# A change to a kernel

A Trainium2 kernel in raw Bass. Each change is traced through the code before it is run; then its result is given, and at the end why.

## The inputs

From the reference program:

~~~python
D_MODEL = 1024
BATCH = 1
SEQ = 512
DEPTH = 1
CHUNK = 64
Q_BLOCK = 128
HEAD_DIM = 64
N_DIFF_HEADS = 4
N_SB_HEADS = 8
DIFF_WIDTH = N_DIFF_HEADS * 2 * HEAD_DIM
SB_WIDTH = N_SB_HEADS * HEAD_DIM
MIX_WIDTH = DIFF_WIDTH + SB_WIDTH
IN_WIDTH = 3 * MIX_WIDTH
D_FF = 4 * D_MODEL
ROPE_THETA = 10000.0
NORM_EPS = 1e-6
N_MOD = 6
DEPTH_2 = 2
N_MIXERS = 2
EXPAND = 2
D_INNER = EXPAND * D_MODEL
CONV_WIDTH = 31
CONV_IN_PROJ = 3 * D_INNER
RET_HEADS = 4
RET_QK_DIM = D_MODEL // RET_HEADS
RET_V_DIM = D_INNER // RET_HEADS
RET_IN_PROJ = 2 * RET_HEADS * RET_QK_DIM + 2 * D_INNER
CHUNK_2 = 128
ROPE_BASE = 10000.0
EPS = 1e-6
N_CONV_LAYERS = (DEPTH_2 + 1) // 2
N_RET_LAYERS = DEPTH_2 // 2
_first_inputs = second_inputs
_narrow_inputs = second_inputs
M_HEADS = 8
M_DQK = 64
M_DV = 128
M_QK = M_HEADS * M_DQK
M_V = M_HEADS * M_DV
M_CONV = 4
S_HEADDIM = 64
S_INNER = D_MODEL
S_HEADS = S_INNER // S_HEADDIM
S_GROUPS = 4
S_STATE = 128
S_CONV = 4
D_FF_3 = 2752
FFN_CONV = 3
def setup_inputs(seed=0):
    out = dict(first_inputs(seed))
    for name, value in second_inputs(seed + 1).items():
        if name != "x":
            out[name + "_2"] = value
    for name, value in third_inputs(seed + 2).items():
        if name != "x":
            out[name + "_3"] = value
    return out
def setup_inputs(seed=0):
    import zlib
    import numpy as np
    out = dict(_drawn_inputs(seed))
    spreads = {}
    factors = {'mix_norm_g': 3.235, 'lambda_q1': 5.858, 'lambda_k2': 8.0, 'diff_subln_g': 4.43}
    for name, (base, spread) in spreads.items():
        noise = np.random.default_rng([zlib.crc32(name.encode()), seed]).standard_normal(out[name].shape)
        drawn = base * np.exp(spread * noise) if base else spread * noise
        out[name] = __import__('jax').numpy.asarray(drawn.astype(out[name].dtype))
    for name, factor in factors.items():
        out[name] = (out[name] * factor).astype(out[name].dtype)
    return out
~~~

## The kernel

This version passes the check below. Parts that the changes do not touch are left out, as marked.

~~~python
import math
from contextlib import ExitStack, contextmanager
import concourse.bass as bass
import numpy as np
from concourse import mybir
F32 = mybir.dt.float32
F32R = mybir.dt.float32r
I32 = mybir.dt.int32
ALU = mybir.AluOpType
ACT = mybir.ActivationFunctionType
AX_X = mybir.AxisListType.X
ds = bass.ds
P = 128
S = 512
NB = S // P
D = 1024
KC = D // P
TW = 256
# ... lines 19 to 71 left out
    for _ in range(3):
# ... lines 73 to 81 left out
def col(st, name, c, rows=P):
# ... lines 83 to 85 left out
def sems(nc, ctx, prefix, names):
    taken = {s.num for s in FINISHED}
    made = []
    for n in names.split():
        s = ctx.enter_context(nc.semaphore(f"{prefix}_{n}"))
        while s.num in taken:
            s = ctx.enter_context(nc.semaphore(f"{prefix}_{n}_instead_of_{s.num}"))
        made.append(s)
    CURRENT.extend(made)
    SEMS_OF.setdefault(id(ctx), []).extend(made)
    return made
class Part:
    def __init__(self, ctx):
        self.ctx, self.programs, self.inner = ctx, {}, []
# ... lines 100 to 109 left out
def meeting(nc, name):
    ctx = ExitStack()
    met, = sems(nc, ctx, name, "met")
    part = Part(ctx)
    def meet(e):
        e.drain().then_inc(met, 1)
        e.wait_ge(met, 3)
    def follow(e):
        e.wait_ge(met, 3)
    part.tensor(meet)
    part.scalar(meet)
    part.vector(meet)
    part.follow = follow
    return part
def zeroing(steps, passed=None):
    part = Part(ExitStack())
    done = [s for step in steps if isinstance(step, Part) for s in SEMS_OF.get(id(step.ctx), [])]
    @part.sync
    def _(sp):
        if passed:
            sp.wait_ge(*passed)
        for s in done:
            sp.sem_clear(s)
# ... lines 133 to 137 left out
    for n, part in enumerate(parts):
        before = meeting(nc, f"{name}{n}")
# ... lines 140 to 148 left out
        def _(sp):
            for s in FINISHED:
                sp.sem_clear(s)
        for part in parts:
# ... lines 153 to 156 left out
    for part in parts:
# ... lines 158 to 161 left out
def load_parts(nc, st, t):
    ctx = ExitStack()
# ... lines 164 to 170 left out
    moves, r, st.col0 = [], 0, {}
# ... lines 172 to 174 left out
        st.col0[name] = r
# ... lines 176 to 211 left out
    part, behind_norm, beside_weights, columns, lam_part = (Part(c) for c in (ctx, *(ExitStack() for _ in range(4))))
    part.c_act = c_act
    part.first_turned = turned, 1
    @part.sync
    def _(sp):
        sp.dma_start(xt, t["x"][0].rearrange("(b p) n -> p b n", p=P)).then_inc(x_in, 16)
# ... lines 218 to 233 left out
    def _(act):
        for dst, src in other_moves[AT_ONCE:AT_ONCE + BEHIND_NORM]:
            act.dma_start(dst, src).then_inc(rows_in, 16)
# ... lines 237 to 247 left out
        for half in range(2):
# ... lines 249 to 252 left out
    def _(act):
        act.wait_ge(lam_done, 1)
        act.activation(st.small[:, 2:4], st.small[:, 0:2], ACT.Exp).then_inc(lam_done, 1)
    @part.gpsimd
    def _(pool):
        pool.memset(rows.rearrange("p s n -> p (s n)"), 0.0).then_inc(cleared, 1)
    @part.tensor
    def _(pe):
        pe.wait_ge(squares_in, 16)
        pe.wait_ge(x_in, 16)
        for c in range(KC):
            if c >= 4:
                pe.wait_ge(x_out, c - 3)
            for b in range(NB):
                mm = pe.transpose(st.PS[:, c % 4, b * P:(b + 1) * P], xt[:, b, c * P:(c + 1) * P], st.ident)
            mm.then_inc(xt_turned, 1)
        pe.wait_ge(first_rows_in, 16 * len(first_moves))
        pe.transpose(st.PS[:, 7, 0:P], rows[:, 0, :], st.ident).then_inc(turned, 1)
    @part.vector
    def _(dve):
        for e, c in st.eps.items():
            ins = dve.memset(c, e)
        ins.then_inc(params_out, 1)
    @columns.tensor
    def _(pe):
        pe.wait_ge(rows_in, 16 * len(other_moves))
        for s in range(1, 8):
            mm = pe.transpose(st.PS[:, 4 + (s - 1) // 4, (s - 1) % 4 * P:(s - 1) % 4 * P + used[s]],
                              rows[0:used[s], s, :], st.ident[0:used[s], 0:used[s]])
        mm.then_inc(turned, 1)
    @columns.scalar
    def _(act):
        act.wait_ge(turned, 2)
        act.activation(st.params[:, P:5 * P], st.PS[:, 4, :], ACT.Copy)
        act.activation(st.params[:, 5 * P:n_rows], st.PS[:, 5, 0:tail_rows], ACT.Copy).then_inc(params_out, 1)
# ... lines 288 to 302 left out
    part.eps_in = params_out, 1
    return part, behind_norm, beside_weights, columns, lam_part
def modulation_parts(nc, st, t, c_act, first_turned, norm_sum):
    ctx = ExitStack()
# ... lines 307 to 309 left out
    landed = sems(nc, ctx, "ada", " ".join(f"landed{s}" for s in range(N)))
    free = sems(nc, ctx, "ada", " ".join(f"free{s}" for s in range(N)))
    asked, added, by_pe, later_added, later_summed = sems(
# ... lines 313 to 321 left out
    part, rest, later_v = (Part(c) for c in (ctx, ExitStack(), ExitStack()))
# ... lines 323 to 328 left out
    def _(sp):
        for n in range(first):
            load(sp, SLOT(n % N), n % N, n // N, n * TW)
        sp.wait_ge(free[0], rounds + 1)
# ... lines 333 to 339 left out
    def _(pool):
        for s in range(N):
            pool.nop().then_inc(free[s], 1)
# ... lines 343 to 377 left out
    def _(dve):
        dve.wait_ge(c_act, 1)
        for k, n in enumerate(by_dve):
            dve.wait_ge(landed[n % N], 16 * (n // N) + 16)
            accumulate(dve, SLOT(n % N), sums[:, 2 * k, :], sums[:, 2 * k + 1, :])
            dve.drain().then_inc(added, 1)
            dve.sem_inc(free[n % N], 1)
# ... lines 385 to 392 left out
    def _(dve):
        dve.wait_ge(*first_turned)
        dve.tensor_copy(st.params[:, 0:P], st.PS[:, 7, 0:P])
        dve.wait_ge(by_pe, 1)
        dve.drain()
        bias_and_gain(dve, 0, 2 * KC, 0, "mix_norm_g")
    @later_v.vector
    def _(dve):
        dve.drain()
        with dve.Fori(0, later // N) as i:
            for s in range(N):
                dve.wait_ge(landed[s], i * 16 + 16 * (rounds + 1))
                even = later_sums[:, ds(i * N + s, 1), :]
                accumulate(dve, LATER_SLOT(s)[:, :, :], even.rearrange("p a n -> p (a n)"), odd_sum)
                dve.drain().then_inc(free[s], 1)
                dve.tensor_tensor(even.rearrange("p a n -> p (a n)"), even.rearrange("p a n -> p (a n)"), odd_sum, ALU.add)
                dve.drain().then_inc(later_added, 1)
# ... lines 410 to 412 left out
        def _(pe):
            pe.wait_ge(later_added, n1)
            for n in range(n0, n1):
                for b in range(2):
                    mm = pe.matmul(st.PS[:, 6, 2 * (first + n) + b:2 * (first + n) + b + 1],
                                   later_sums[:, n, b * P:(b + 1) * P], st.ones[:, 0:1], start=True, stop=True)
            mm.then_inc(later_summed, 1)
# ... lines 420 to 424 left out
    def _(dve):
        dve.wait_ge(later_summed, len(later_pe))
        bias_and_gain(dve, 2 * KC, 6 * KC, 1, "ffn_norm_g")
    part.second_slot_free = second_slot_free
    first_slot_read = free[0], rounds + 1 + later // N
    return part, rest, load_later, later_v, later_pe, later_end, first_slot_read
def norm_part(nc, st, name, src, width, eps, gain, shift=None, out=None, split=None, centre=False,
              silu=False, times=None, tmp=None, scratch=None, src_ready=None, banks=(4, 5), banks_free=None):
    ctx = ExitStack()
    n = len(src)
    squared, added, rstd_in, scaled = sems(nc, ctx, name, "squared added rstd scaled")
    total, centred = sems(nc, ctx, name, "total centred") if centre else [None, None]
    silued, timed = sems(nc, ctx, name, "silued timed") if silu else [None] * 2
    hi_in, lo_in = sems(nc, ctx, name, "hi lo") if split else [None, None]
    scratch = st.spare[:, 0:6, :] if scratch is None else scratch
# ... lines 440 to 445 left out
    part = Part(ctx)
    part.out_ready = lambda c: (scaled, c + 1)
    part.ready = lambda k: (lo_in, k + 1)
    @part.tensor
    def _(pe):
        if banks_free:
            pe.wait_ge(*banks_free())
        if centre:
            for c in range(n):
                pe.wait_ge(*src_ready(c))
# ... lines 456 to 461 left out
    def _(act):
        act.drain()
        for c in range(n):
            if centre:
                act.wait_ge(centred, c + 1)
            elif src_ready:
                act.wait_ge(*src_ready(c))
# ... lines 469 to 475 left out
        def hi(c):
            if times:
                act.wait_ge(timed, c + 1)
            if shift and not silu and not out:
                act.activation(split[0][c], y[c], ACT.Identity, bias=shift[c]).then_inc(hi_in, 1)
            else:
                act.activation(split[0][c], y[c], ACT.Copy).then_inc(hi_in, 1)
        LAG = 3 if silu else 0
        for c in range(n + LAG):
            if c < n and (silu or split or shift_after):
                act.wait_ge(scaled, c + 1)
                if silu:
                    act.activation(y[c], y[c], ACT.Silu, bias=shift[c]).then_inc(silued, 1)
# ... lines 489 to 494 left out
    def _(dve):
# ... lines 496 to 504 left out
        def lo(c):
            dve.wait_ge(hi_in, c + 1)
            dve.scalar_tensor_tensor(split[1][c], y[c], shift[c] if b_folded else 0.0,
                                     split[0][c].bitcast(F32), ALU.add, ALU.subtract).then_inc(lo_in, 1)
        MULT, LO = 2, (5 if times else 3)
        dve.drain()
        for c in range(n + LO):
            if c < n:
                dve.scalar_tensor_tensor(y[c], src[c], gain[c], rstd, ALU.mult, ALU.mult).then_inc(scaled, 1)
# ... lines 514 to 519 left out
def first_norm_parts(nc, st, src, eps, gain, shift, hi, lo, tmp, scratch, eps_in):
    ctx = ExitStack()
    squared, added, rstd_in, scaled, hi_in, lo_in = sems(nc, ctx, "n1", "squared added rstd scaled hi lo")
    sums, apply = Part(ctx), Part(ExitStack())
    SUMSQ, rstd = st.PS[:, 5, :], scratch[:, 5, :]
    def norm_sum(pe, c):
        pe.wait_ge(squared, c + 1)
        pe.matmul(SUMSQ, st.ones, scratch[:, c % 4, :], start=(c == 0), stop=(c == KC - 1)).then_inc(added, 1)
    @sums.scalar
    def _(act):
        act.drain()
        for c in range(KC):
            if c >= 4:
                act.wait_ge(added, c - 3)
            act.activation(scratch[:, c % 4, :], src[c], ACT.Square).then_inc(squared, 1)
# ... lines 535 to 538 left out
        act.activation(rstd, scratch[:, 0, :], ACT.Exp, scale=-0.5).then_inc(rstd_in, 1)
    @apply.scalar
    def _(act):
        for c in range(KC):
            act.wait_ge(scaled, c + 1)
            act.activation(hi[c], tmp[c], ACT.Identity, bias=shift[c]).then_inc(hi_in, 1)
    @apply.vector
    def _(dve):
        def low(c):
            dve.wait_ge(hi_in, c + 1)
# ... lines 549 to 552 left out
        for c in range(KC + 2):
            if c < KC:
                dve.scalar_tensor_tensor(tmp[c], src[c], gain[c], rstd, ALU.mult, ALU.mult).then_inc(scaled, 1)
# ... lines 556 to 558 left out
class EarlyNorm:
    def __init__(self, nc, st, name, src_seg, eps, gain, split, shift=None, inner=None, scratch=19):
        self.nc, self.st, self.src, self.eps, self.gain, self.split = nc, st, src_seg, eps, gain, split
        self.shift, self.inner = shift, inner
        self.ctx = ExitStack()
        (self.raw_hi, self.raw_lo, self.squared, self.added, self.total, self.rstd_in, self.made, self.hi_in,
         self.lo_in) = sems(
# ... lines 566 to 568 left out
        if inner:
            self.mixed, self.gained, self.rescaled = sems(nc, self.ctx, name, "mixed gained rescaled")
        A = st.A
# ... lines 572 to 581 left out
        src_seg.after = self.after_tile
        self.part = Part(self.ctx)
# ... lines 584 to 593 left out
    def scalar(self, act):
        st, X = self.st, self.st.X
        def squares(c):
            act.wait_ge(*self.src.result_ready(c))
# ... lines 598 to 605 left out
        def raw(c):
            act.activation(self.RH[c], X[:, c, :], ACT.Copy, scale=self.gain[c]).then_inc(self.raw_hi, 1)
# ... lines 608 to 627 left out
        for c in range(8):
            act.wait_ge(self.made, c + 1)
            y = st.PS[:, 4 + c % 2, :]
            if self.shift:
                act.activation(self.split[0][c], y, ACT.Identity, bias=self.shift[c]).then_inc(self.hi_in, 1)
            else:
                act.activation(self.split[0][c], y, ACT.Copy).then_inc(self.hi_in, 1)
        for c in range(8 * bool(self.inner)):
            act.activation(X[:, c, :], X[:, c, :], ACT.Copy, scale=self.inner[3][c]).then_inc(self.gained, 1)
    def raw_low(self, dve, c):
        dve.wait_ge(self.raw_hi, c + 1)
        dve.scalar_tensor_tensor(self.RL[c], self.st.X[:, c, :], self.gain[c], self.RH[c].bitcast(F32),
# ... lines 640 to 651 left out
    def vector(self, dve):
        st, X = self.st, self.st.X
# ... lines 654 to 656 left out
        if self.inner:
# ... lines 658 to 662 left out
            dve.scalar_tensor_tensor(self.acc[0], self.sq[1][0], self.eps, self.sums[0],
                                     ALU.mult, ALU.add).then_inc(self.mixed, 1)
        dve.wait_ge(self.rstd_in, 1)
        def low(c):
            dve.wait_ge(self.hi_in, c + 1)
            dve.scalar_tensor_tensor(self.split[1][c], st.PS[:, 4 + c % 2, :], self.shift[c] if self.shift else 0.0,
                                     self.split[0][c].bitcast(F32), ALU.add, ALU.subtract).then_inc(self.lo_in, 1)
        for c in range(9):
# ... lines 671 to 673 left out
            if c < 8:
                dve.scalar_tensor_tensor(st.PS[:, 4 + c % 2, :], X[:, c, :], self.gain[c], self.rstd,
# ... lines 676 to 694 left out
    def take(self, dve, acc):
        st = self.st
# ... lines 697 to 703 left out
            dve.drain()
            parts = v[:, 0:4].rearrange("p (b n) -> p b n", n=2)
            dve.tensor_tensor(v[:, 4:6], parts[:, :, 0], parts[:, :, 1], ALU.add)
            dve.drain()
            for b in range(2):
                dve.tensor_scalar(self.first[:, b, :], self.first[:, b, :], v[:, 4 + b:5 + b], None, ALU.add)
# ... lines 710 to 716 stand in the diff
        self.added, self.total, self.centred, self.squared, self.summed, self.rstd_in, self.scaled, self.hi_in, \
            self.lo_in = sems(nc, self.ctx, name, "added total centred squared summed rstd scaled hi lo")
# ... lines 719 to 725 stand in the diff
        self.TOTAL, self.SUMSQ = st.PS[:, 4, :], st.PS[:, 5, :]
        src_seg.after = self.after_tile
        self.part = Part(self.ctx)
        self.part.scalar(self.scalar)
        self.part.vector(self.vector)
        self.part.tensor(self.tensor)
    def ready(self, k):
        return self.lo_in, k + 1
    def after_tile(self, dve, i, p):
        X = self.st.X
        for c in (4 * i + 2 * p, 4 * i + 2 * p + 1):
# ... lines 737 to 739 left out
            if self.pre:
                dve.wait_ge(self.gained, c + 1)
                dve.tensor_tensor(self.own[0], self.own[0], self.own[c], ALU.add)
            dve.tensor_tensor(self.acc, X[:, 0, :] if c == 1 else self.acc, X[:, c, :],
                              ALU.add).then_inc(self.added, 1)
    def tensor(self, pe):
        X, ones = self.st.X, self.st.ones
        pe.wait_ge(self.added, 5)
        pe.matmul(self.TOTAL, ones, self.acc, start=True, stop=False)
        for c in (6, 7):
            pe.wait_ge(*((self.gained, c + 1) if self.pre else self.src.result_ready(c)))
            mm = pe.matmul(self.TOTAL, ones, X[:, c, :], start=False, stop=(c == 7))
        mm.then_inc(self.total, 1)
        if self.pre:
            for n, k in enumerate((0, 6, 7)):
                pe.matmul(self.SUMSQ, ones, self.own[k], start=(n == 0), stop=False)
        for c in range(KC):
            pe.wait_ge(self.squared, c + 1)
            pe.matmul(self.SUMSQ, ones, self.sq[c % 4], start=(c == 0 and not self.pre),
                      stop=(c == KC - 1)).then_inc(self.summed, 1)
    def scalar(self, act):
        st, X = self.st, self.st.X
        act.drain()
        for c in range(KC if self.pre else 0):
            act.wait_ge(*self.src.result_ready(c))
            if 3 <= c < 6:
                act.wait_ge(self.added, c - 2)
            act.activation(self.own[c], X[:, c, :], ACT.Square, scale=self.weight)
            act.drain()
            act.activation(X[:, c, :], X[:, c, :], ACT.Copy, scale=self.pre[0][c]).then_inc(self.gained, 1)
        for c in range(KC):
            act.wait_ge(self.centred, c + 1)
            if c >= 4:
                act.wait_ge(self.summed, c - 3)
            act.activation(self.sq[c % 4], X[:, c, :], ACT.Square).then_inc(self.squared, 1)
        act.wait_ge(self.summed, KC)
# ... lines 776 to 781 stand in the diff
        for c in range(KC):
            act.wait_ge(self.lo_in, c + 1)
            act.activation(X[:, c, :], X[:, c, :], ACT.Identity, bias=self.bias[c])
    def vector(self, dve):
        X = self.st.X
        dve.wait_ge(self.total, 1)
        dve.tensor_scalar(self.mean, self.TOTAL, 1.0 / D, None, ALU.mult)
        dve.drain()
        for c in range(KC):
            dve.tensor_tensor(X[:, c, :], X[:, c, :], self.mean, ALU.subtract).then_inc(self.centred, 1)
        dve.wait_ge(self.rstd_in, 1)
        dve.drain()
        def low(c):
            dve.wait_ge(self.hi_in, c + 1)
            dve.scalar_tensor_tensor(self.split[1][c], X[:, c, :], self.bias[c], self.split[0][c].bitcast(F32),
                                     ALU.add, ALU.subtract).then_inc(self.lo_in, 1)
        for c in range(KC + 2):
# ... lines 799 to 805 stand in the diff
    dve.drain()
    dve.tensor_tensor(st.vec[:, :, 1], columns, st.vec[:, :, 0].bitcast(F32), ALU.subtract)
def split_part(nc, st, name, src, hi, lo):
    ctx = ExitStack()
    made, hi_in, lo_in = sems(nc, ctx, name, "made hi lo")
    part = Part(ctx)
    part.ready = lambda k: (lo_in, k + 1)
    @part.scalar
    def _(act):
        act.wait_ge(made, 1)
        for c in range(len(src)):
            act.activation(hi[c], src[c], ACT.Copy).then_inc(hi_in, 1)
    @part.vector
    def _(dve):
        dve.drain().then_inc(made, 1)
        for c in range(len(src)):
            dve.wait_ge(hi_in, c + 1)
            dve.tensor_tensor(lo[c], src[c], hi[c].bitcast(F32), ALU.subtract).then_inc(lo_in, 1)
    return part
class Phase:
    def __init__(self, col0, act=None, dve=None, order=None, takes=None, more=None, act_more=None, halves=None):
        self.col0, self.act, self.dve, self.more, self.act_more = col0, act, dve, more, act_more
        self.halves = halves
        self.order = order or ("act+dve" if act and dve else "act" if act else "dve")
        self.takes = takes
        self.stages = self.order in ("act+dve", "dve+act", "gate")
class Seg:
    def __init__(self, w, rhs, rounds, phases, stride=2 * TW, mode="features", row0=0, rows=D, width=TW, ready=None):
        self.w, self.rhs, self.rounds, self.phases, self.mode = w, rhs, rounds, phases, mode
        self.row0, self.rows, self.stride, self.width, self.ready = row0, rows, stride, width, ready
        self.k_order = None
        self.made_by = self.beside = self.beside_load = self.after = self.early = None
        for p, ph in enumerate(phases):
            if ph.order == "act+dve" and ph.takes is None:
                ph.takes = p
# ... lines 841 to 849 left out
    def result_ready(self, chunk):
        if self.made_by is not None:
# ... lines 852 to 866 left out
def seg_tiles(eng, seg, peel=False):
# ... lines 868 to 872 left out
    peel = peel or seg.early is not None
# ... lines 874 to 884 left out
def weights_part(nc, st, name, steps):
    ctx = ExitStack()
    landed = sems(nc, ctx, name, "landed0 landed1")
    freed = sems(nc, ctx, name, "acc_free0 acc_free1")
    split_done, multiplied, staged, posted, taken, asked, made, rounded = sems(
# ... lines 890 to 911 left out
        before = sum((g.base + q) % 2 == slot for q in range(p))
# ... lines 913 to 921 left out
    part = Part(ctx)
    part.inner = [g for g in steps if isinstance(g, Part)]
# ... lines 924 to 1040 left out
    def _(act):
        for s in range(SLOTS):
            act.nop().then_inc(freed[s], 1)
        def round_stage(g, ph, i, p):
            act.wait_ge(made, g.made_at(i, p))
            act.activation(ph.halves[0][:, ds(i * 4 + 2 * p, 2), :], st.stage[:, p, :, :],
                           ACT.Copy).then_inc(rounded, 1)
# ... lines 1048 to 1076 left out
def to_chunks(st, c0, func=ACT.Copy, scale=1.0, step=4):
# ... lines 1078 to 1093 left out
def add_to_x(st, gate=None, x_scale=1.0):
# ... lines 1095 to 1106 left out
def rope_parts(nc, st, t, tables_free, groups=((0, 4, 1), (5, 2, 6), (3, 7))):
    ctx = ExitStack()
    tables_in, rotated, by_sin, done = sems(nc, ctx, "rope", "tables_in rotated by_sin done")
# ... lines 1110 to 1116 left out
    def _(sp):
        sp.wait_ge(*tables_free)
        sp.dma_start(st.spare[:, 0:2, :], t["rope"]).then_inc(tables_in, 16)
    def group(chunks_of):
        part = Part(ExitStack())
        @part.tensor
        def _(pe):
            for c in chunks_of:
                n = ORDER.index(c)
                if BANK[n] in BANK[:n]:
                    pe.wait_ge(by_sin, max(k for k in range(n) if BANK[k] == BANK[n]) + 1)
                pe.matmul(ROTATED(c), st.sq["rot"], st.A[:, c, :], start=True, stop=True).then_inc(rotated, 1)
        @part.vector
        def _(dve):
            dve.wait_ge(tables_in, 16)
            for c in chunks_of:
                dve.wait_ge(rotated, ORDER.index(c) + 1)
                dve.tensor_tensor(SINED(c), ROTATED(c), sin, ALU.mult).then_inc(by_sin, 1)
                dve.tensor_tensor(st.A[:, c, :], st.A[:, c, :], cos, ALU.mult)
            dve.drain()
            for c in chunks_of:
                dve.tensor_tensor(st.A[:, c, :], st.A[:, c, :], SINED(c), ALU.add).then_inc(done, 1)
            dve.drain()
        return part
    return tables, [group(g) for g in groups], lambda h: (done, max(ORDER.index(h), ORDER.index(4 + h)) + 1)
def attention_part(nc, st, rope_done, hi, lo):
    ctx = ExitStack()
    (scored, maxed, exped, weighted, turned, wt_copied, summed, squared, ss_in, rstd_in, head_out) = sems(
        nc, ctx, "diff", "scored maxed exped weighted turned wt_copied summed squared ss rstd head_out")
    z_in, logged, sp_in, joined, suffixed, a_in, pv_done, pair_out, opened, hi_in, lo_in = sems(
# ... lines 1147 to 1149 left out
    last = DH * NB
# ... lines 1151 to 1159 left out
    Z, L, SP, AW = flat(st.PS[:, 0:3, :]), flat(st.spare[:, 1:4, :]), flat(st.spare[:, 4:7, :]), flat(st.spare[:, 7:10, :])
# ... lines 1161 to 1167 left out
    part = Part(ctx)
    part.ready = lambda k: (lo_in, SPLIT.index(k) + 1)
    part.k_order = SPLIT
    part.first_head_done = head_out, 1
    @part.tensor
    def _(pe):
# ... lines 1174 to 1183 left out
        def turn(n):
# ... lines 1185 to 1192 left out
            mm.then_inc(turned, 1)
# ... lines 1194 to 1203 left out
        def square_sum(h):
            pe.wait_ge(squared, h + 1)
            pe.wait_ge(wt_copied, min(NB * h + NB + 1, last))
            pe.matmul(TURNED, st.ones, SQ, start=True, stop=True).then_inc(ss_in, 1)
        def logits(h, blocks):
            c, half = h // 2, slice(64 * (h % 2), 64 * (h % 2) + 64)
# ... lines 1210 to 1247 left out
        def values(h):
            c, half = h // 2, slice(64 * (h % 2), 64 * (h % 2) + 64)
# ... lines 1250 to 1435 left out
    def _(pool):
        for h in range(SH - 1):
            pool.wait_ge(sp_in, later_of(h))
            if h:
                pool.wait_ge(suffixed, first_of(h - 1))
            pool.tensor_tensor(JOINED, area(SP, 1, 2), area(SP, 2), ALU.add)
            pool.drain()
            pool.tensor_tensor(JOINED[:, P:2 * P], JOINED[:, P:2 * P], area(SP, 3), ALU.add).then_inc(joined, 1)
    return part
def rotary_parts(nc, st, t, memory_free, chunk_ready):
    ctx = ExitStack()
# ... lines 1447 to 1452 left out
    def _(sp):
        sp.wait_ge(*memory_free)
        sp.dma_start(posi, t["positions_2"].to_broadcast([P, S])).then_inc(pos_in, 16)
    @sines.scalar
    def _(act):
        act.wait_ge(angled, 1)
        act.activation(sin, ang, ACT.Sin)
        act.activation(half_sin, ang, ACT.Sin, scale=0.5).then_inc(sine, 1)
# ... lines 1461 to 1470 left out
        for part in TWO_PI:
# ... lines 1472 to 1494 left out
def retention_part(nc, st, t):
    ctx = ExitStack()
    decay_in, scored, decayed, pv_done, copied, squared, added, ss_in, rstd_in, normed = sems(
# ... lines 1498 to 1503 left out
    part, release = Part(ctx), Part(ExitStack())
    @part.sync
    def _(sp):
        sp.dma_start(st.spare[:, 0:4, :], t["decay"]).then_inc(decay_in, 16)
# ... lines 1508 to 1591 left out
    def _(pe):
        pe.wait_ge(decayed, NB * RET_HEADS)
        pe.wait_ge(copied, NB * RET_HEADS)
    @release.scalar
    def _(act):
        act.wait_ge(normed, NB * RET_HEADS)
# ... lines 1598 to 1606 left out
def gates_parts(nc, st, rows_ready):
    ctx = ExitStack()
    biased, logged, scanned, turned, m_ready, floor_in = sems(nc, ctx, "gates", "biased logged scanned turned m floor")
    hs = slice(0, M_HEADS)
    g_i, g_f, t1, t2, F, negM, floor, one = (st.A[hs, c, :] for c in range(24, 32))
    part, rest = Part(ctx), Part(ExitStack())
# ... lines 1613 to 1643 left out
    def _(act):
        act.preload_act_table_set(EXP_AND_LOG)
        act.wait_ge(biased, 1)
        act.activation(t1, g_f, ACT.Abs)
        act.drain()
        act.activation(t1, t1, ACT.Exp, scale=-1.0)
        act.drain()
        act.activation(t1, t1, ACT.Ln, bias=1.0).then_inc(logged, 1)
        act.wait_ge(m_ready, 1)
        act.activation(floor, t2, ACT.Exp, scale=-1.0).then_inc(floor_in, 1)
    @rest.tensor
    def _(pe):
        pe.wait_ge(scanned, 1)
        pe.wait_ge(floor_in, 1)
        for n, rows in enumerate((g_i, floor)):
            for b in range(NB):
                at = (n * NB + b) * M_HEADS
                mm = pe.transpose(st.PS[:, 6, at:at + M_HEADS], rows[:, b * P:(b + 1) * P], st.ident[hs, hs])
        mm.then_inc(turned, 1)
    return part, rest
def mlstm_part(nc, st):
    ctx = ExitStack()
    (scored, spread, exped, weighted, pv_done, kept, squared, measured, rstd_in, scaled, turned, head_out) = sems(
        nc, ctx, "ml", "scored spread exped weighted pv kept squared measured rstd scaled turned head_out")
# ... lines 1668 to 1679 left out
    part = Part(ctx)
    @part.tensor
    def _(pe):
        def score(h, b):
            c, half = h // 2, slice(64 * (h % 2), 64 * (h % 2) + 64)
# ... lines 1685 to 1705 left out
        def turn(h):
            pe.wait_ge(scaled, h + 1)
# ... lines 1708 to 1711 left out
            mm.then_inc(turned, 1)
# ... lines 1713 to 1726 left out
    def _(act):
# ... lines 1728 to 1740 left out
        def out(h):
            act.wait_ge(turned, h + 1)
# ... lines 1743 to 1745 left out
        for h in range(M_HEADS):
            for b in range(NB):
# ... lines 1748 to 1750 left out
                act.activation(W(h, b)[:, at(b)], st.PS[:, 2 + h % 2, at(b)], ACT.Exp,
                               bias=st.cols[:, 16 * b + h:16 * b + h + 1]).then_inc(exped, 1)
# ... lines 1753 to 1763 left out
    def _(dve):
# ... lines 1765 to 1778 left out
        def scale(h):
# ... lines 1780 to 1783 left out
            ins.then_inc(scaled, 1)
# ... lines 1785 to 1817 left out
def steps_parts(nc, st, rows_ready):
    ctx = ExitStack()
    biased, logged, rate_in, dt_in, summed, ended, decayed, turned, free, cols_in = sems(
# ... lines 1821 to 1823 left out
    part, rest = Part(ctx), Part(ExitStack())
# ... lines 1825 to 1852 left out
    def _(dve):
        dve.wait_ge(turned, 1)
        dve.tensor_scalar(st.cols[:, 0:64], st.PS[:, 6, 0:64], -1.0, None, ALU.mult)
        dve.tensor_copy(st.cols[:, 64:128], st.PS[:, 6, 64:128])
        dve.tensor_copy(st.spare[:, 9, 64:192], st.PS[:, 6, 128:256])
        dve.drain().then_inc(cols_in, 1)
    @part.scalar
    def _(act):
# ... lines 1861 to 1868 left out
        act.activation(t1, t1, ACT.Ln, bias=1.0).then_inc(logged, 1)
# ... lines 1870 to 1875 left out
    def _(pe):
        pe.wait_ge(dt_in, 1)
        pe.wait_ge(summed, 1)
        pe.wait_ge(decayed, 1)
        for n, rows in enumerate((total, dt, grown, left)):
            for b in range(NB):
                mm = pe.transpose(st.PS[:, 6, 64 * n + 16 * b:64 * n + 16 * b + 16], rows[:, b * P:(b + 1) * P],
                                  st.ident[hs, hs])
        mm.then_inc(turned, 1)
    return part, rest
def mamba_inputs_part(nc, st, name, first, x_ready, banks_free):
    ctx = ExitStack()
    turned, scaled = sems(nc, ctx, name, "turned scaled")
    XT = st.A[:, 0:8, :].rearrange("p (b c) n -> p b (c n)", b=NB)
    dt = st.cols[:, 64:128].rearrange("p (b h) -> p b h", b=NB)
    part = Part(ctx)
    part.done = (scaled, 4)
    @part.tensor
    def _(pe):
        pe.wait_ge(*banks_free)
        for c in range(first, first + 4):
            pe.wait_ge(*x_ready(c))
            for b in range(NB):
                mm = pe.transpose(st.PS[:, 4 + c % 4, b * P:(b + 1) * P], st.A[:, 16 + c, b * P:(b + 1) * P], st.ident)
            mm.then_inc(turned, 1)
    @part.vector
    def _(dve):
        for c in range(first, first + 4):
            dve.wait_ge(turned, c - first + 1)
            dve.tensor_tensor(XT[:, :, c * P:(c + 1) * P].rearrange("p b (r n) -> p b r n", r=2),
                              st.PS[:, 4 + c % 4, :].rearrange("p (b r n) -> p b r n", b=NB, r=2),
                              dt[:, :, 2 * c:2 * c + 2].unsqueeze(3).to_broadcast([P, NB, 2, 64]),
                              ALU.mult).then_inc(scaled, 1)
    return part
def mamba_parts(nc, st, b_ready, x_done):
    ctx = ExitStack()
    (bt_in, bt_kept, end_in, dec_in, cb_in, kept, xd_in, s_in, state_in, spread, exped, weighted, pv_done, crossed,
     joined, turned, out_in) = sems(
# ... lines 1914 to 1930 left out
    turn, front, part = Part(ExitStack()), Part(ExitStack()), Part(ctx)
# ... lines 1932 to 1943 left out
    def _(pe):
        pe.wait_ge(*x_done)
        for g in range(S_GROUPS):
            pe.wait_ge(*b_ready(g))
        for b in range(NC):
            for g in range(S_GROUPS):
                mm = pe.transpose(st.PS[:, 4 + b, g * P:(g + 1) * P], st.A[:, 24 + g, b * P:(b + 1) * P], st.ident)
            mm.then_inc(bt_in, 1)
        pe.matmul(st.PS[:, 7, 0:64], st.ident[:, P - 1:P].to_broadcast([P, P]), st.spare[:, 9, 64:128],
                  start=True, stop=True).then_inc(end_in, 1)
    @turn.scalar
    def _(act):
        for b in range(NC):
            act.wait_ge(bt_in, b + 1)
            act.activation(BT[b], st.PS[:, 4 + b, :], ACT.Copy).then_inc(bt_kept, 1)
        act.wait_ge(end_in, 1)
        act.activation(st.spare[:, 9, 192:256], st.PS[:, 7, 0:64], ACT.Copy).then_inc(dec_in, 1)
    @front.gpsimd
    def _(pool):
        pool.wait_ge(*x_done)
        for b in range(NC):
            if b == 2:
                pool.wait_ge(s_in, 1)
            pool.tensor_tensor(heads_of(XD[b]), heads_of(XT[:, b, :]),
                               left[:, b, :].unsqueeze(2).to_broadcast([P, S_HEADS, 64]), ALU.mult).then_inc(xd_in, 1)
    @front.tensor
    def _(pe):
        state(pe, 0)
    @part.tensor
    def _(pe):
# ... lines 1974 to 2001 left out
        def back(c):
# ... lines 2003 to 2007 left out
            mm.then_inc(turned, 1)
# ... lines 2009 to 2037 left out
    def _(act):
        act.wait_ge(s_in, 1)
        act.activation(STATE[0], S_NEW, ACT.Copy).then_inc(state_in, 1)
        for h in range(S_HEADS):
# ... lines 2042 to 2044 left out
            for q in range(NB):
                ins = act.activation(W(h)[:, q * P:(q + 1) * P], st.PS[:, h % 2, q * P:(q + 1) * P], ACT.Exp,
                                     bias=st.cols[:, 16 * q + h:16 * q + h + 1])
            ins.then_inc(exped, 1)
    @part.vector
    def _(dve):
# ... lines 2051 to 2079 left out
        def skip(c):
            dve.wait_ge(turned, c + 1)
# ... lines 2082 to 2103 left out
def group_norm_parts(nc, st, src, gain, hi, lo, src_ready):
    ctx = ExitStack()
    squared, ss_in, rstd_in, scaled, hi_in, done = sems(nc, ctx, "gn", "squared ss rstd scaled hi done")
    SQ = lambda c: st.spare[:, 8 + c, :]
    squares, part = Part(ctx), Part(ExitStack())
    part.ready = lambda k: (done, k + 1)
    @squares.scalar
    def _(act):
        for c in range(8):
            act.wait_ge(*src_ready(c))
            act.activation(SQ(c), src[c], ACT.Square).then_inc(squared, 1)
    @part.tensor
    def _(pe):
        pe.wait_ge(squared, 8)
        for g in range(S_GROUPS):
            pe.matmul(st.PS[:, 4 + g, :], st.ones, SQ(2 * g), start=True, stop=False)
            pe.matmul(st.PS[:, 4 + g, :], st.ones, SQ(2 * g + 1), start=False, stop=True).then_inc(ss_in, 1)
    @part.scalar
    def _(act):
        act.preload_act_table_set(EXP_AND_LOG)
        for g in range(S_GROUPS):
            act.wait_ge(ss_in, g + 1)
            act.activation(SQ(2 * g), st.PS[:, 4 + g, :], ACT.Ln, bias=st.eps_col(1e-6), scale=1.0 / (2 * P))
            act.drain()
            act.activation(SQ(2 * g), SQ(2 * g), ACT.Exp, scale=-0.5).then_inc(rstd_in, 1)
        for c in range(8):
            act.wait_ge(scaled, c + 1)
            act.activation(hi[c], src[c], ACT.Copy).then_inc(hi_in, 1)
    @part.vector
    def _(dve):
        dve.drain()
        for c in range(8 + 3):
            if c < 8:
                dve.wait_ge(rstd_in, c // 2 + 1)
                dve.scalar_tensor_tensor(src[c], src[c], gain[c], SQ(c // 2 * 2),
                                         ALU.mult, ALU.mult).then_inc(scaled, 1)
            if c >= 3:
# ... lines 2141 to 2176 stand in the diff
        for b, m in enumerate(rows):
            w = weight(taps - 1 - back, b, m)
            if back == 0:
                ins = e.tensor_scalar(out[0:m, b, :], acc[0:m, b, :], w, None, ALU.mult)
            else:
                ins = e.scalar_tensor_tensor(out[0:m, b, back:S], acc[0:m, b, 0:S - back], w,
# ... lines 2183 to 2186 left out
def param(st, name, c, m=P):
    return st.params[0:m, ds(c + st.col0[name], 1)]
def conv_tiles(st, w, rhs, n, col0, dst, name, bias, taps, first=0):
# ... lines 2190 to 2192 left out
    def act(e, acc, i, p):
        for b in range(2):
            x = st.A[:, ds(i * 4 + (dst + 2 * p + b), 1), :]
            ins = e.activation(x, x, ACT.Silu, bias=param(st, bias, i * 4 + (2 * p + b + first)))
        return ins
    return tiles(w, rhs, n, col0, act=act, dve=dve, order="dve+act")
def conv_module_steps(nc, st, w, rhs, rescale):
    ctx = ExitStack()
    products, half_in, begun, gate_free, pool_done, going, summed = sems(
        nc, ctx, "dw", "products half_in begun gate_free pool_done going summed")
    pad = CONV_K - 1
    U = st.spare[:, 0:3, :].rearrange("p c n -> p (c n)")[:, 0:2 * (S + 32)].rearrange("p (b n) -> p b n", b=2)
    gate = st.spare[:, 3:5, :]
    sums = st.PS[:, 4:8, :]
    halfway = st.spare[:, 5:7, :]
    wts = st.spare[:, 9, 0:2 * CONV_K].rearrange("p (k b) -> p k b", b=2)
    pool_sum = st.spare[:, 10:12, :]
    PROD = (pool_sum, gate, st.spare[:, 12:14, :], st.spare[:, 14:16, :], st.extra[:, :, :], st.A[:, 14:16, :])
# ... lines 2211 to 2222 left out
    def act_products(e, i, p):
        e.wait_ge(half_in, i * 2 + (p // 3 + 1))
        for n in range(2):
            for b in range(2):
# ... lines 2227 to 2229 left out
                e.activation(sums[:, 2 * (k % 2) + b, :], U[:, b, k:k + S], ACT.Identity,
                             bias=param(st, "conv_dw_b_2", i * 4 + (2 * (p // 3) + b)) if n == 0 else 0.0,
                             scale=wts[:, k, b:b + 1]).then_inc(begun, 1)
        for k in range(BESIDE):
            for b in range(2):
                ins = e.activation(PROD[k][:, b, :], U[:, b, k:k + S], ACT.Copy, scale=wts[:, k, b:b + 1])
# ... lines 2236 to 2242 left out
    def add_products(e, i, p):
# ... lines 2244 to 2248 left out
        pair = i * 2 + (p // 3 - 1)
        for half in (p % 3,) if not isinstance(i, int) or i < 4 else (0, 1):
            if half == 0:
                e.wait_ge(products, pair + 1)
                e.sem_inc(going, 1)
            for k in range(1, BESIDE // 2) if half == 0 else range(BESIDE // 2, BESIDE):
# ... lines 2255 to 2288 left out
def gated_ffn_steps(nc, st, t, H, B, first_ready):
# ... lines 2290 to 2292 left out
    def pair(g, j0, rounds, width, ready):
# ... lines 2294 to 2338 left out
def program(nc, t, out, stop=None):
    ctx = ExitStack()
    st = Store()
# ... lines 2342 to 2345 left out
    with ctx:
        base = -(-nc.sbuf_base // 32) * 32
        st.Bh, st.Bl = sb("Bh", [P, KC, S], F32R), sb("Bl", [P, KC, S], F32R)
        st.spare = nc.alloc_sbuf_tensor_at("spare", [P, 2 * KC, S], F32, offset=base)
        assert nc.sbuf_base >= base + 2 * KC * S * 4
        st.X = sb("X", [P, KC, S])
        early = -(-nc.sbuf_base // 32) * 32
        st.A = sb("A", [P, 32, S])
        st.early = nc.alloc_sbuf_tensor_at("early", [P, 2 * KC, S], F32R, offset=early)
        assert nc.sbuf_base == early + 32 * S * 4
        st.raw = sb("raw", [P, 8, S])
        st.Wh, st.Wl = sb("Wh", [P, SLOTS, KC, TW], F32R), sb("Wl", [P, SLOTS, KC, TW], F32R)
        st.Hh, st.Hl = sb("Hh", [P, KC, S], F32R), sb("Hl", [P, KC, S], F32R)
        st.params = sb("params", [P, 8 * P])
        st.squares = sb("squares", [P, len(CONST_SQ), P])
        st.round_sq = sb("round_sq", [P, 3, P], F32R)
        st.ident_r, st.causal_neg_r, st.strict_neg_r = (st.round_sq[:, k, :] for k in range(3))
        st.small = sb("small", [P, 16])
        st.cols = sb("cols", [P, 128])
        mod = sb("mod", [P, 64])
        st.heads = sb("heads", [16, 8])
        st.skip = sb("skip", [P, 8])
        st.inv_freq = sb("inv_freq", [P, 1])
        misc = sb("misc", [P, 8])
        st.extra = sb("extra", [P, 2, S])
        st.vec = sb("vec", [P, KC, 2], F32R)
        st.vec_sum = sb("vec_sum", [P, 8])
        st.gain_3_4 = sb("gain_3_4", [P, 2 * KC])
        st.PS = ctx.enter_context(nc.psum_tensor("PS", [P, 8, S], F32))
        st.mod, st.gain = mod[:, 0:48], mod[:, 48:64]
        st.neg_lam, st.subln = misc[:, 0:1], misc[:, 1:2]
        st.eps = {1e-6: misc[:, 2:3], 1e-5: misc[:, 3:4], 1e-5 * 1e-6: misc[:, 4:5]}
        st.eps_col = lambda e: st.eps[e]
        st.sq = {n: st.squares[:, k, :] for k, n in enumerate(CONST_SQ)}
        st.ident, st.ones = st.sq["ident"], st.sq["ones"]
        st.raw_slot = lambda s: st.raw[:, 4 * s:4 * s + 4, :].rearrange("p c (h n) -> p (c h) n", h=2)
        st.stage = st.A[:, 28:32, :].rearrange("p (s b) n -> p s b n", s=2)
        A = lambda a, n: chunks(st.A, a, n)
        X = chunks(st.X, 0, KC)
        H, B = (st.Hh, st.Hl), (st.Bh, st.Bl)
        halves = lambda pair: (chunks(pair[0], 0, KC), chunks(pair[1], 0, KC))
        both = (chunks(st.Hh, 0, 8) + chunks(st.Bh, 0, 8), chunks(st.Hl, 0, 8) + chunks(st.Bl, 0, 8))
        pcols = lambda name, n, first=0: [col(st, name, first + c) for c in range(n)]
# ... lines 2389 to 2418 left out
            def _(dve):
                vector_halves(st, dve, st.mod[:, 24:32])
                a, b = (st.col0[name] for name in ("final_norm_g", "conv_norm_2"))
                dve.tensor_tensor(st.gain_3_4[:, 0:KC], st.params[:, a:a + KC], st.params[:, b:b + KC], ALU.mult)
                dve.tensor_scalar(st.gain_3_4[:, KC:2 * KC], st.params[:, a:a + KC], D ** -0.5, None, ALU.mult)
# ... lines 2424 to 2426 left out
        def second_steps(attention, done):
            w_out = tiles(t["w_out"][0], H, 4, 0, dve=add_to_x(st, st.mod[:, 16:24]), ready=attention.ready)
            w_out.k_order = attention.k_order
            norm2 = EarlyNorm(nc, st, "n2", w_out, 1e-6, gcols(1), halves(H), shift=mcols(3))
            ffn = []
# ... lines 2432 to 2442 left out
            def rescale(pool):
                pool.wait_ge(norm4.rstd_in, 3)
                for c in range(KC):
                    pool.wait_ge(norm4.gained, c + 1)
                    pool.tensor_tensor(st.X[:, c, :], st.X[:, c, :], rstd3, ALU.mult).then_inc(norm4.rescaled, 1)
# ... lines 2448 to 2453 left out
            norm5 = norm_part(nc, st, "n5", A(0, 16), D_INNER, 1e-6, pcols("conv_ln_g_2", 16),
                              pcols("conv_ln_b_2", 16), centre=True, silu=True, times=A(16, 16),
                              split=both, scratch=st.spare[:, 10:16, :], src_ready=conv_in.chunk_ready,
# ... lines 2457 to 2479 left out
        at_gb = at_ga + D
        def rows_to(c, n):
            def act(e, acc, i, p):
                return e.activation(st.A[0:n, c, :], acc[0:n, 0, :], ACT.Copy)
            return act
        def third_steps():
# ... lines 2486 to 2503 left out
            gate1 = tiles(rw, H, 4, 4096 + D, act=gate, dve=to_a)
            second = split_part(nc, st, "rs", A(8, 8), *halves(H))
            out0 = tiles(ro, B, 4, 0, dve=add_to_x(st), ready=gate0.result_ready)
            out1 = tiles(ro, H, 4, 0, row0=D, dve=add_to_x(st), ready=second.ready)
            norm7_8 = CentredNorm(nc, st, "n78", out1, 1e-5, pcols("in_ln_g_3", 8), pcols("in_ln_b_3", 8), halves(H),
                                  pre=(pcols("final_norm_2", 8), 1e-6))
# ... lines 2510 to 2518 left out
        def fourth_steps():
# ... lines 2520 to 2528 left out
            keys, queries = ([conv_tiles(st, w3, H, 1, at_xbc + D + (2 * k + n) * TW, 24 + 4 * k + 2 * n, "sc",
# ... lines 2530 to 2534 left out
            return [
# ... lines 2536 to 2538 left out
                tiles(t["p_a_3"][0], B, 4, 0, dve=gated, ready=o.result_ready),
# ... lines 2540 to 2543 left out
        def fifth_steps():
# ... lines 2545 to 2549 left out
                e.drain()
                return e.tensor_tensor(s, s, st.A[:, ds(i * 4 + (8 + 2 * p), 2), :], ALU.add)
            z = tiles(w3, H, 4, at_z, act=staged_copy(st, ACT.Silu), dve=times_y)
            gb = [tiles(w3, H, 2, at_gb + 2 * n * TW, act=to_chunks(st, 4 * n, ACT.Sigmoid)) for n in range(2)]
            y_squares, y_norm = group_norm_parts(nc, st, A(16, 8), pcols("s_norm_g_3", 8), *halves(B), src_ready=z.result_ready)
            p_b = tiles(t["p_b_3"][0], B, 4, 0, dve=on_stage(st, merge), halves=H, ready=y_norm.ready)
# ... lines 2556 to 2567 stand in the diff
        steps += more[:-1] + [zeroing([attention, *more[:-3]])] + more[-1:] + third_steps()
        stage(nc, *start, weights_part(nc, st, "w1", steps))
        if stop != "w1":
            stage(nc, weights_part(nc, st, "w2", fourth_steps() + fifth_steps()))
def kernel(**inputs):
    import concourse.bacc as bacc
    from concourse.bass_utils import run_bass_kernel_spmd
# ... lines 2575 to 2580 left out
    out = nc.dram_tensor("out", (1, S, D), F32, kind="ExternalOutput").ap()
# ... lines 2582 to 2584 left out
~~~

## The check

Each version is built for the chip and then run in the instruction-level simulator with its race detector on. The run must end, and the outputs must be finite and agree with the reference within bounds. A version can fail by a data race, a semaphore race, a deadlock, NaN or inf, wrong values, a read of memory that it has not written, or a refusal by the build. The simulator fills memory that was never written with NaN and refuses most reads of bytes that still belong to an earlier tile. The race detector takes semaphore waits and drains, with what follows from them, as order. Queue order serves between TensorE's matmuls and transposes, except in the row-tile case below; on another engine it does not order a compute instruction's write after an earlier compute instruction's read, whatever the distance. It also counts as data races, when nothing orders them, two engines on one PSUM bank and 32-partition quadrant, reads included; two matmuls from different row tiles of one tiling mode into one bank and quadrant; and two Pool instructions in which different Q7 cores both read or both write the same 16 partitions, the cores being counted from each operand's start partition. A wait on an engine's compute instruction covers its earlier compute instructions. Most reads of SBUF or PSUM bytes last written under another tensor's name are refused, padding included.

## Change 1, to the kernel above

~~~diff
--- before.py
+++ after.py
@@ -710,7 +710,7 @@
         dve.drain().then_inc(self.made, 1)
         return self.first
 class CentredNorm:
-    def __init__(self, nc, st, name, src_seg, eps, gain, bias, split, pre=None):
+    def __init__(self, nc, st, name, src_seg, eps, gain, bias, split=None, pre=None, scratch=None):
         self.st, self.src, self.gain, self.bias, self.split, self.pre = st, src_seg, gain, bias, split, pre
         self.eps = eps * pre[1] if pre else eps
         self.ctx = ExitStack()
@@ -719,7 +719,8 @@
         if pre:
             self.gained, = sems(nc, self.ctx, name, "gained")
             self.weight = eps ** 0.5
-        spare = lambda k: st.spare[:, k, :]
+        scratch = st.spare if scratch is None else scratch
+        spare = lambda k: scratch[:, k, :]
         self.acc, self.mean, self.rstd = spare(0), spare(1), spare(2)
         self.sq = [spare(3 + k) for k in range(4)]
         self.own = [spare(7), spare(9), spare(8), spare(9), spare(8), spare(9), spare(10), spare(11)]
@@ -776,6 +777,11 @@
         act.activation(self.sq[0], self.SUMSQ, ACT.Ln, bias=st.eps_col(self.eps), scale=1.0 / D)
         act.drain()
         act.activation(self.rstd, self.sq[0], ACT.Exp, scale=-0.5).then_inc(self.rstd_in, 1)
+        if not self.split:
+            for c in range(KC):
+                act.wait_ge(self.scaled, c + 1)
+                act.activation(X[:, c, :], X[:, c, :], ACT.Identity, bias=self.bias[c]).then_inc(self.hi_in, 1)
+            return
         for c in range(KC):
             act.wait_ge(self.scaled, c + 1)
             act.activation(self.split[0][c], X[:, c, :], ACT.Identity, bias=self.bias[c]).then_inc(self.hi_in, 1)
@@ -799,7 +805,7 @@
             if c < KC:
                 dve.scalar_tensor_tensor(X[:, c, :], X[:, c, :], self.gain[c], self.rstd,
                                          ALU.mult, ALU.mult).then_inc(self.scaled, 1)
-            if c >= 2:
+            if c >= 2 and self.split:
                 low(c - 2)
 def vector_halves(st, dve, columns):
     dve.tensor_copy(st.vec[:, :, 0], columns)
@@ -2141,36 +2147,44 @@
                 dve.wait_ge(hi_in, min(c - 1, 8))
                 dve.tensor_tensor(lo[c - 3], src[c - 3], hi[c - 3].bitcast(F32), ALU.subtract).then_inc(done, 1)
     return squares, part
-def store_part(nc, st, out):
+def store_part(nc, st, out, chunk_done):
     ctx = ExitStack()
-    turned, copied, stored = sems(nc, ctx, "out", "turned copied stored")
+    turned, halves_copied, vector_copied, stored = sems(nc, ctx, "out", "turned halves_copied vector_copied stored")
     Y = st.A[:, 0:8, :].rearrange("p (b c) n -> p b (c n)", b=NB)
+    half = lambda h: slice(4 * P * h, 4 * P * h + 4 * P)
     part = Part(ctx)
     @part.tensor
     def _(pe):
-        for b in range(NB):
-            for c in range(KC):
+        for c in range(KC):
+            pe.wait_ge(*chunk_done(c))
+            for b in range(NB):
                 mm = pe.transpose(st.PS[:, 2 * b + c // 4, (c % 4) * P:(c % 4 + 1) * P],
                                   st.X[:, c, b * P:(b + 1) * P], st.ident)
             mm.then_inc(turned, 1)
+    @part.vector
+    def _(dve):
+        dve.wait_ge(turned, 4)
+        for b in range(NB):
+            dve.tensor_copy(Y[:, b, half(0)], st.PS[:, 2 * b, :]).then_inc(halves_copied, 1)
+        dve.wait_ge(turned, 8)
+        for b in range(2, NB):
+            dve.tensor_copy(Y[:, b, half(1)], st.PS[:, 2 * b + 1, :]).then_inc(vector_copied, 1)
     @part.scalar
     def _(act):
-        for b in range(0, NB, 2):
-            act.wait_ge(turned, b + 1)
-            act.activation(Y[:, b, :].rearrange("p (c n) -> p c n", c=2), st.PS[:, 2 * b:2 * b + 2, :],
-                           ACT.Copy).then_inc(copied, 1)
-    @part.vector
-    def _(dve):
-        for b in range(1, NB, 2):
-            dve.wait_ge(turned, b + 1)
-            dve.tensor_copy(Y[:, b, :].rearrange("p (c n) -> p c n", c=2), st.PS[:, 2 * b:2 * b + 2, :]).then_inc(copied, 1)
+        act.wait_ge(turned, 8)
+        for b in range(2):
+            act.activation(Y[:, b, half(1)], st.PS[:, 2 * b + 1, :], ACT.Copy).then_inc(halves_copied, 1)
     @part.sync
     def _(sp):
-        for pair in range(2):
-            sp.wait_ge(copied, 2 * pair + 2) if pair else sp.wait_ge(copied, NB)
-            sp.dma_start(out[0].rearrange("(b p) n -> p b n", p=P)[:, 2 * pair:2 * pair + 2, :],
-                         Y[:, 2 * pair:2 * pair + 2, :]).then_inc(stored, 16)
-        sp.wait_ge(stored, 32)
+        to = out[0].rearrange("(b p) n -> p b n", p=P)
+        sp.wait_ge(halves_copied, NB)
+        sp.wait_ge(turned, 8)
+        sp.dma_start(to[:, :, half(0)], Y[:, :, half(0)]).then_inc(stored, 16)
+        sp.wait_ge(halves_copied, NB + 2)
+        sp.dma_start(to[:, 0:2, half(1)], Y[:, 0:2, half(1)]).then_inc(stored, 16)
+        sp.wait_ge(vector_copied, 2)
+        sp.dma_start(to[:, 2:4, half(1)], Y[:, 2:4, half(1)]).then_inc(stored, 16)
+        sp.wait_ge(stored, 48)
     return part
 def short_conv(st, e, out, acc, taps, weight, rows):
     for back in range(taps):
@@ -2556,12 +2570,12 @@
             w_out = tiles(t["w_out_3"][0], H, 4, 0, dve=add_to_x(st, x_scale=ALPHA), ready=p_b.result_ready)
             ln1 = CentredNorm(nc, st, "l1", w_out, 1e-5, pcols("ln1_g_3", 8), pcols("ln1_b_3", 8), halves(H))
             ffn = gated_ffn_steps(nc, st, t, H, B, ln1.ready)
-            ln2 = norm_part(nc, st, "l2", X, D, 1e-5, pcols("ln2_g_3", 8), pcols("ln2_b_3", 8),
-                            out=X, centre=True, src_ready=ffn[-1].result_ready)
+            ln2 = CentredNorm(nc, st, "l2", ffn[-1], 1e-5, pcols("ln2_g_3", 8), pcols("ln2_b_3", 8),
+                              scratch=st.A[:, 16:28, :])
             return [
                 z, y_squares, gb[0], y_norm, gb[1],
-                p_b, w_out, ln1.part, *ffn, ln2,
-                meeting(nc, "last"), store_part(nc, st, out)]
+                p_b, w_out, ln1.part, *ffn, ln2.part,
+                store_part(nc, st, out, lambda c: (ln2.hi_in, c + 1))]
         start, steps = first_steps()
         attention = steps[-1]
         more = second_steps(attention, [*start, *steps[:-1]])
~~~

### Trace

1. The hunks in order.
   - `CentredNorm.__init__`: `split` may be absent, and there is a new argument `scratch`.
   - Scratch: `spare(k)` now indexes `scratch`, which is `st.spare` by default. It gives acc (0), mean (1), rstd (2), sq (3 to 6) and own (7 to 11).
   - `scalar`: without a split, ACT adds the bias into X in place, increments `hi_in` and returns.
   - `vector`: `low` is skipped without a split.
   - `store_part`: it takes `chunk_done`. The loops run c outside and b inside. Semaphores are `turned`, `halves_copied`, `vector_copied`, `stored`. There are six half-row copies and three DMAs.
   - `fifth_steps`: ln2 becomes a `CentredNorm` over `ffn[-1]` with scratch A[16:28]. `meeting(nc, "last")` goes.

2. Arguments. `pre` stays None for ln2, so `self.eps` is 1e-5, a key of `st.eps`. The n78 and l1 calls pass `halves(H)` in the eighth place, which is still `split`, and `pre` by keyword. Both keep their meaning.

3. Does the no-split path leave a wait unmet? ACT waits `scaled >= c + 1`. DVE increments `scaled` once for each c in 0..7, and trips 8 and 9 do nothing. The `return` skips `act.wait_ge(self.lo_in, c + 1)`, a semaphore nobody would increment. PE's store waits ask `hi_in` 1 to 8, and ACT gives exactly eight. There is no hang here.

4. Order on X. For c=0 DVE centres X[0] (`centred` 1), ACT squares it into sq[0], PE sums it, and DVE rescales after `rstd_in`. That increment follows the squares on ACT, so the rewrite of X[0] is ordered after ACT's read. PE's reads of X[6] and X[7] for TOTAL come before `total`, which DVE waits for. ACT rewrites X[c] after `scaled` c+1, and PE transposes it after `hi_in` c+1. For c=7 the same chain ends at `hi_in` 8.

5. Scratch bytes. acc is A[16], mean A[17], rstd A[18], sq A[19..22]; the own entries reach slice index 11, so a 12-chunk view suffices. Before its first read, acc is written by the c=1 add, mean by the `tensor_scalar`, sq by Square and rstd by Exp, all under tensor A. `early` covers only A[0:16] and `stage` only A[28:32]. Whether the last FFN tiles still use A[16:28] depends on lines 2290 to 2338, which are left out, so nothing is concluded there.

6. PSUM after the meeting is removed. The transposes for c=0..3 write banks 0, 2, 4, 6; c=4..7 write banks 1, 3, 5, 7. DVE reads TOTAL in bank 4 before the first `centred`, and ACT reads SUMSQ in bank 5 before `rstd_in`; both precede `hi_in` 1. DVE's final accumulator reads into X also precede its `scaled` increments, which ACT waits for. After `turned` 4, DVE reads even banks while PE writes odd banks. After `turned` 8 DVE reads banks 5 and 7, and ACT reads 1 and 3. No two engines meet on a bank in the printed lines.

7. Y is A[0:8]. Can its first write overtake a matmul that reads those bytes as `early`? DVE writes after `turned >= 4`, which PE increments behind all its earlier matmuls. ACT writes after `turned >= 8`. The Trainium skill's TensorE page says matmuls complete in program order, so that increment covers them. Every element the DMAs read has been rewritten under A, provided the DMA waits for the right copies.

8. So what do the copy waits guarantee? DVE does:
   `dve.wait_ge(turned, 4)`
   `dve.tensor_copy(Y[:, b, half(0)], st.PS[:, 2 * b, :]).then_inc(halves_copied, 1)` for b=0..3, four increments.
   ACT does:
   `act.wait_ge(turned, 8)`
   `act.activation(Y[:, b, half(1)], ...).then_inc(halves_copied, 1)` for b=0,1, two more on the same semaphore.
   SP's first wait is `sp.wait_ge(halves_copied, NB)`, threshold 4 out of a total of 6. It is meant to stand for DVE's four copies.

9. Is there an order that puts ACT's two increments after DVE's four? ACT needs only `turned` 8. PE reaches 8 from `chunk_done(7)`, that is `hi_in` 8, which needs `scaled` 8. DVE's `scaled` increments come before its store copies, so nothing on that path includes a store copy. PE's transposes for c=4..7 have no wait on DVE. Hence this schedule is allowed: DVE finishes b=0 and b=1 (value 2), PE reaches `turned` 8, ACT finishes both its halves (value 4), and SP passes while DVE's b=2 and b=3 are open.

10. Does the next line close it? `sp.wait_ge(turned, 8)` follows. It proves that the transposes finished, but says nothing of DVE's copies; it even agrees with the state in which ACT may already have incremented. It would serve only if ACT's increments were held until SP had passed, and no ACT line waits for SP. The DMA `to[:, :, half(0)]` would then read Y[:, 2:4, half(0)] while it is being written. The timing may favour DVE, since it starts at `turned` 4, but a duration is not an order.

11. The remaining waits. `halves_copied >= 6` is the full total, so it names one set of increments. `vector_copied >= 2` has one producer and covers DVE's last two halves. `stored` reaches 48 from three DMAs and is waited at the full total. The old code waited `copied` at its total, 4, for both DMAs, so its two producers did no harm; the partial threshold is new.

12. Weighing. The build has no new illegal operand: ACT and DVE read fp32 PSUM and write fp32 SBUF, and the DMAs touch only SBUF and DRAM. The norm chain closes. The one open fault is the threshold 4 on a semaphore with two unordered producers. The ambiguous wait is met before the DMA that it should guard, so a semaphore race ranks first and the data race on Y is its consequence. Values would probably be right in the simulated timing. The forecast is a failure by semaphore race at `sp.wait_ge(halves_copied, NB)`.

Verdict before the run: it fails with a semaphore race (chance of passing: 15 in 100).

### Result

The version failed with a semaphore race.

~~~text
SemaphoreRace: SP (I-12285) waits for semaphore $178 out_halves_copied >= 4, which can be met by DVE (I-17930) (incremented it to 1), DVE (I-17931) (incremented it to 2), DVE (I-17932) (incremented it to 3), DVE (I-17933) (incremented it to 4) and also by DVE (I-17930) (incremented it to 1), DVE (I-17931) (incremented it to 2), Activation (I-16026) (incremented it to 5), Activation (I-16027) (incremented it to 6): on hardware the wait may pass after either.
~~~

## Trying a fix

Step 9 found this: out_halves_copied >= 4 is met by DVE's 1 to 4, or by DVE's 1 and 2 with Activation's pair, listed as 5 and 6. The early threshold needs one producer, so DVE's six copies go on vector_copied and halves_copied keeps only ACT's two.

~~~diff
--- before.py
+++ after.py
@@ -2166,5 +2166,5 @@
         dve.wait_ge(turned, 4)
         for b in range(NB):
-            dve.tensor_copy(Y[:, b, half(0)], st.PS[:, 2 * b, :]).then_inc(halves_copied, 1)
+            dve.tensor_copy(Y[:, b, half(0)], st.PS[:, 2 * b, :]).then_inc(vector_copied, 1)
         dve.wait_ge(turned, 8)
         for b in range(2, NB):
@@ -2178,10 +2178,10 @@
     def _(sp):
         to = out[0].rearrange("(b p) n -> p b n", p=P)
-        sp.wait_ge(halves_copied, NB)
+        sp.wait_ge(vector_copied, NB)
         sp.wait_ge(turned, 8)
         sp.dma_start(to[:, :, half(0)], Y[:, :, half(0)]).then_inc(stored, 16)
-        sp.wait_ge(halves_copied, NB + 2)
+        sp.wait_ge(halves_copied, 2)
         sp.dma_start(to[:, 0:2, half(1)], Y[:, 0:2, half(1)]).then_inc(stored, 16)
-        sp.wait_ge(vector_copied, 2)
+        sp.wait_ge(vector_copied, NB + 2)
         sp.dma_start(to[:, 2:4, half(1)], Y[:, 2:4, half(1)]).then_inc(stored, 16)
         sp.wait_ge(stored, 48)
~~~

vector_copied now rises on DVE alone: four counts for the first halves, then two, so the wait for 4 has one meaning and the wait for 6 is the total. ACT's two counts meet the wait for 2. No semaphore is added. The remaining risk is a fault that the first message hid, above all the norm's scratch in A[16:28] against the left-out FFN lines. A pass is likely. Chance of passing: 80 in 100.

The patched version passed the check.

The pass confirms that DVE's six counts on `vector_copied` and ACT's two on `halves_copied` satisfy the check; the patched version was not run on a chip. The patch cures the fault and gives up nothing of the change. "The early threshold needs one producer" is too strict: ACT's increments ordered after DVE's four, by an added wait in the ACT program, would also serve. The kept `sp.wait_ge(turned, 8)` guards no copy.

## Why change 1 failed

The rule comes from the message: a wait that different sets of increments can meet is refused. An increment left uncounted is safe when ordered after the wait or after the counted increments; ACT's were ordered after neither. Before the change both DMAs waited for `copied` at its total, which admits one set.

On a chip the output could be wrong. The Trainium skill's overview says engines run unsynchronized, so the first DMA may read `Y[:, 2:4, half(0)]` before DVE has written it. No run on a chip showed this.

The trace in hindsight. The forecast of the trace was right. Steps 8 and 9 decided it, with step 10's finding that `turned` 8 says nothing of DVE's copies.

Step 1 is false in "six half-row copies". DVE makes 4 + 2 and ACT makes 2, so there are eight, of which six increment `halves_copied`. The verdict does not use that count. Step 2 is false in saying that the n78 and l1 calls both pass `pre` by keyword: n78 does, and l1 leaves it at None. Both calls still keep their meaning. Step 10 is too strict in "It would serve only if ACT's increments were held until SP had passed": the wait for 4 would also be sound with ACT's increments ordered after DVE's four, and in either case it is that order, not `sp.wait_ge(turned, 8)`, that makes it so.

Step 5 left open whether the last FFN tiles still use A[16:28]. Step 6's claim on DVE's accumulator reads rests partly on left-out lines of `add_to_x`. The failing result settles neither. The patched version keeps ln2, its scratch and the removed meeting as shown, so the check accepts them.

To carry over. When a change puts two engines' increments on one semaphore and waits for less than their total, check whether anything orders the second engine's increments after that wait, or after the increments it is meant to count. A wait on their common upstream semaphore does neither.
